# A change to a kernel

A Trainium2 kernel in raw Bass. Each change is traced through the code before it is run; then its result is given, and at the end why.

## The inputs

From the reference program:

~~~python
D_MODEL = 2048
BATCH = 1
SEQ = 256
DEPTH = 1
CHUNK = 64
HEAD_DIM = 64
A_Q_HEADS = D_MODEL // 2 // HEAD_DIM
A_KV_HEADS = A_Q_HEADS // 8
A_GROUP = A_Q_HEADS // A_KV_HEADS
A_WINDOW = 128
A_WINDOW_CHUNKS = A_WINDOW // CHUNK
B_HEADS = D_MODEL // 2 // HEAD_DIM
B_LEFT_CHUNKS = 8
B_REL_CLIP = 256
T5_BUCKETS = 32
T5_MAX_DIST = 128
D_FF = -(-8 * D_MODEL // (3 * 256)) * 256
A_QW = A_Q_HEADS * HEAD_DIM
A_KVW = A_KV_HEADS * HEAD_DIM
B_W = B_HEADS * HEAD_DIM
IN_COLS = A_QW + 2 * A_KVW + 3 * B_W + 2 * D_MODEL
EPS = 1e-6
NEG = -1e30
kernel_name = 'hybrid_swa_sink_chunk_relbias_block'
_drawn_inputs = setup_inputs
def setup_inputs(seed: int = 0) -> dict:
    key = jax.random.key(seed)
    ks = jax.random.split(key, 17)
    def nrm(k, shape, scale):
        return jax.random.normal(k, shape, jnp.float32) * scale
    return {
        'x': nrm(ks[0], (BATCH, SEQ, D_MODEL), 1.0),
        'norm_mix_g': 1.0 + nrm(ks[1], (DEPTH, D_MODEL), 0.02),
        'w_in': nrm(ks[2], (DEPTH, D_MODEL, IN_COLS), D_MODEL ** -0.5),
        'q_norm_a': 1.0 + nrm(ks[3], (DEPTH, HEAD_DIM), 0.02),
        'k_norm_a': 1.0 + nrm(ks[4], (DEPTH, HEAD_DIM), 0.02),
        'sink_a': nrm(ks[5], (DEPTH, A_Q_HEADS), 1.0),
        't5_bias': nrm(ks[6], (T5_BUCKETS, A_Q_HEADS), 0.3),
        'q_norm_b': 1.0 + nrm(ks[7], (DEPTH, HEAD_DIM), 0.02),
        'k_norm_b': 1.0 + nrm(ks[8], (DEPTH, HEAD_DIM), 0.02),
        'rel_bias_b': nrm(ks[9], (DEPTH, B_HEADS, 2 * B_REL_CLIP + 1), 0.3),
        'w_branch_a': nrm(ks[10], (DEPTH, A_QW, D_MODEL), A_QW ** -0.5),
        'w_branch_b': nrm(ks[11], (DEPTH, B_W, D_MODEL), B_W ** -0.5),
        'w_out': nrm(ks[12], (DEPTH, D_MODEL, D_MODEL), D_MODEL ** -0.5),
        'norm_ffn_g': 1.0 + nrm(ks[13], (DEPTH, D_MODEL), 0.02),
        'w_ffn_gate': nrm(ks[14], (DEPTH, D_MODEL, D_FF), D_MODEL ** -0.5),
        'w_ffn_up': nrm(ks[15], (DEPTH, D_MODEL, D_FF), D_MODEL ** -0.5),
        'w_ffn_down': nrm(ks[16], (DEPTH, D_FF, D_MODEL), D_FF ** -0.5),
    }
def setup_inputs(seed=0):
    import zlib
    import numpy as np
    out = dict(_drawn_inputs(seed))
    spreads = {}
    factors = {'norm_mix_g': 8.0,
     'q_norm_a': 8.0,
     'k_norm_a': 8.0,
     'sink_a': 8.0,
     'q_norm_b': 8.0,
     'k_norm_b': 8.0,
     'norm_ffn_g': 3.788}
    for name, (base, spread) in spreads.items():
        noise = np.random.default_rng([zlib.crc32(name.encode()), seed]).standard_normal(out[name].shape)
        drawn = base * np.exp(spread * noise) if base else spread * noise
        out[name] = __import__('jax').numpy.asarray(drawn.astype(out[name].dtype))
    for name, factor in factors.items():
        out[name] = (out[name] * factor).astype(out[name].dtype)
    return out
~~~

## The kernel

This version passes the check below. Parts that the changes do not touch are left out, as marked.

~~~python
from contextlib import ExitStack
import numpy as np
import concourse.bass as bass
from concourse import mybir
F32 = mybir.dt.float32
F32R = mybir.dt.float32r
ACT = mybir.ActivationFunctionType
ALU = mybir.AluOpType
AX = mybir.AxisListType
P = 128
COLS = 512
GROUP = COLS // P
HD = 64
PIECE_KT = 2
CHUNK_KT = 4
RAW_SLOTS = 4
SPLIT_SLOTS = 4
BIAS_SLOTS = 4
FF_BLOCKS = 4
DMA_RING = 2048
UNIT_KT = 4
UNIT = UNIT_KT * COLS
HI_SLOTS = 4
LO_SLOTS = 3
QUAD_SLOTS = 6
Q_STEPS = 48
B_STEPS = 24
B_QUADS = 5
EPS = 1e-6
NEG = -1e30
# ... lines 31 to 37 stand in the diff
    def __init__(self, kind, n, weight, row0, col0, cols, kts, lhs, kt0, pair):
        self.kind = kind
        self.n = n
        self.first = n == 0
        self.weight, self.row0, self.col0, self.cols = weight, row0, col0, cols
        self.kts, self.pieces = kts, kts // PIECE_KT
        self.lhs, self.kt0 = lhs, kt0
        self.pair = pair
        self.piece0 = 0
        self.chunk0 = 0
        self.set = None
        self.slot = 0
        self.done = 0
        self.prev = self.before = None
def plan(d, qa, kva, qb):
    kt = d // P
    kb = qa // P
    jobs = []
    turn = [0]
    def job(kind, n, weight, row0, col0, cols, kts, lhs, kt0, pair=None):
        if pair is None:
            pair = turn[0]
            turn[0] ^= 1
        jobs.append(Job(kind, n, weight, row0, col0, cols, kts, lhs, kt0, pair))
        return jobs[-1]
    b0 = qa + 2 * kva
    ga0 = b0 + 3 * qb
    job("qk", 0, "w_in", 0, 0, COLS, kt, "x", 0)
    job("kv", 0, "w_in", 0, qa, 2 * kva, kt, "x", 0)
    front = len(jobs)
    for n in range(2, d // COLS):
        job("ga", n, "w_in", 0, ga0 + n * COLS, COLS, kt, "x", 0, 0)
    for n in range(2):
        job("gb", n, "w_in", 0, ga0 + d + n * COLS, COLS, kt, "x", 0, 0)
    after = len(jobs)
# ... lines 73 to 95 left out
        j.before = last_of.get(j.pair)
# ... lines 97 to 258 left out
        if loads[i].name == "N3" and loads[i + 1].name == "22":
            loads[i], loads[i + 1] = loads[i + 1], loads[i]
    def last_use(load):
        p = load.panel
        return {"11": lambda: p.unit["M4"].index - 0.5, "12": lambda: p.unit["M7"].index,
                "22": lambda: p.index("M3", "M7"), "21": lambda: p.unit["M4"].index}.get(
                    load.name, lambda: p.unit[load.name].index)()
    for load in loads:
        slot = min(range(slots), key=lambda i: first_free[i] if held[i] is None else last_use(held[i]))
        load.slot = slot
        if held[slot] is not None:
            load.freed = ("sum", held[slot].panel) if held[slot].name == "11" else ("lo", last_use(held[slot]))
        held[slot] = load
        count[slot] += 1
        load.panel.slot[load.name] = slot
        load.panel.landed[load.name] = 16 * count[slot]
    freed = [("sum", load.panel) if load.name == "11" else ("lo", last_use(load)) for load in held]
    return loads, freed
def bucket_runs(buckets=32, max_dist=128):
    rel = np.arange(REL) - ORIGIN
    nb = buckets // 2
    exact = nb // 2
    n = np.abs(rel)
    large = exact + (np.log(np.maximum(n, 1) / exact) / np.log(max_dist / exact) * (nb - exact)).astype(np.int32)
    bucket = ((rel > 0) * nb + np.where(n < exact, n, np.minimum(large, nb - 1))).tolist()
    rising = [ORIGIN + 1, exact - 1, nb + 1, exact - 1]
    runs, i = [], 0
    while i < REL:
        if i == rising[0]:
            runs.append(tuple(rising))
            i += rising[1]
            continue
        count = next((c for c in range(1, REL - i) if bucket[i + c] != bucket[i]), REL - i)
        runs.append((i, count, bucket[i], 1))
# ... lines 293 to 299 stand in the diff
    NB = D // COLS
    QA, QB = w_branch_a.shape[1], w_branch_b.shape[1]
    KVA = (w_in.shape[2] - QA - 3 * QB - 2 * D) // 2
    HA = QA // HD
    KVH = KVA // HD
    PAIRS = QA // P
    NATT = 2 * PAIRS
    NH = COLS // HD
    NG = 2 * KT + 4
    HP = P // 2
    assert T == 2 and KVA == P and QA == QB and t5_heads.shape[0] == HA and S == 4 * HD
    jobs, after_branch = plan(D, QA, KVA, QB)
    PIECES = jobs[-1].piece0 + jobs[-1].pieces
    Q0 = jobs[2].piece0 - Q_STEPS
    HALVES = ((("qk", 1), ("qk", 2)), (("qk", 3), ("qk", 4)), (("qk", 5), ("v", 1)),
              (("ga", 0), ("ga", 1)))
    first_v, heads = plan_heads(KT, HALVES, Q0)
    q_units = [u for panel in heads for u in panel.order]
    q_loads, q_freed = plan_loads(q_units, [2 * RAW_SLOTS + 2 * slot + 2 for slot in range(RAW_SLOTS)] + [0, 1])
    last_q_slots = dict(zip(q_units[-10:], ((2, 2), (1, 0), (0, 1), (2, 2), (1, 0), (0, 1), (2, 2), (1, 0), (0, 1), (2, 2))))
    q_hi_free, q_lo_free = plan_splits(q_units, 0, Q0, 0, q_units[-8:], None, last_q_slots)
    B0 = after_branch.piece0 - B_STEPS
    gates, branches = plan_branch(KT, QA // P, B0, len(heads))
    b_units = [u for panel in branches for u in panel.order]
    b_loads, b_freed = plan_loads(b_units, [B0 - 2 * RAW_SLOTS + 2 * slot + 2 for slot in range(RAW_SLOTS)] + [B0 + 1])
    last_slots = dict(zip(b_units[-4:], ((3, 1), (2, 0), (0, 2), (3, 0))))
    b_hi_free, b_lo_free = plan_splits(b_units, B0, B0, B0 + 4, (), B0 + 4, last_slots)
    third_out, outs = plan_out(KT, len(heads) + len(branches), PIECES)
    last_out, panels = plan_panels(KT, w_ffn_gate.shape[2] // COLS, NB, PIECES + len(outs.order), outs.n + 1)
    units = outs.order + [u for panel in panels for u in panel.order]
    loads, _ = plan_loads(units, [PIECES - 2 * RAW_SLOTS + 2 * slot + 2 for slot in range(RAW_SLOTS)] + [0, 1])
    H_SETS = 1 + max(j.set for j in jobs if j.set is not None)
    SETS = H_SETS + NB
    last_bb = jobs[-1]
    plan_splits(units, PIECES, PIECES, None, own={outs.order[0]: (HI_SLOTS, LO_SLOTS), outs.order[1]: (HI_SLOTS + 1, LO_SLOTS + 1)},
                spare=after_branch.piece0)
    assert PIECES % SPLIT_SLOTS == 0 and jobs[2].piece0 % SPLIT_SLOTS == 0 and B0 % SPLIT_SLOTS == 0
    weights = {"w_in": w_in, "w_branch_a": w_branch_a, "w_branch_b": w_branch_b, "w_out": w_out,
               "w_ffn_gate": w_ffn_gate, "w_ffn_up": w_ffn_up, "w_ffn_down": w_ffn_down}
    ATT_PIECE0 = next(j.piece0 for j in jobs if j.kind == "ga")
    with ExitStack() as ctx:
        top = [nc.sbuf_base + (-nc.sbuf_base) % 64]
        def take(nbytes):
            offset = top[0]
            top[0] += nbytes + (-nbytes) % 32
            return offset
        def at(name, shape, dt, offset):
            return nc.alloc_sbuf_tensor_at(name, shape, dt, offset=offset)
        def sb(name, shape, dt=F32):
            return at(name, shape, dt, take(int(np.prod(shape[1:])) * 4))
        def sem(name):
            return ctx.enter_context(nc.semaphore(name))
        o_raw = take(RAW_SLOTS * CHUNK_KT * COLS * 4)
        raw = at("raw", [P, RAW_SLOTS, CHUNK_KT * COLS], F32, o_raw)
        o_oT_hi = take(KT * S * 4)
        oT_hi = at("oT_hi", [P, KT, S], F32R, o_oT_hi)
        o_w_hi = take(SPLIT_SLOTS * PIECE_KT * COLS * 4)
        w_hi = at("w_hi", [P, SPLIT_SLOTS, PIECE_KT * COLS], F32R, o_w_hi)
        o_oT_lo = take(KT * S * 4)
        oT_lo = at("oT_lo", [P, KT, S], F32R, o_oT_lo)
        o_w_lo = take(SPLIT_SLOTS * PIECE_KT * COLS * 4)
        w_lo = at("w_lo", [P, SPLIT_SLOTS, PIECE_KT * COLS], F32R, o_w_lo)
        quad = [at(f"quad{i}", [P, UNIT], F32, o_raw + i * UNIT * 4) for i in range(QUAD_SLOTS - 1)]
        quad.append(at(f"quad{QUAD_SLOTS - 1}", [P, UNIT], F32, o_oT_lo))
        u_hi = [at(f"u_hi{i}", [P, UNIT], F32R, o_w_hi + (i - 1) * UNIT * 4) for i in range(HI_SLOTS - 1)]
        u_lo = [at(f"u_lo{i}", [P, UNIT], F32R, o_w_lo + (i - 1) * UNIT * 4) for i in range(LO_SLOTS)]
        assert o_raw + (QUAD_SLOTS - 1) * UNIT * 4 <= o_w_hi - UNIT * 4 and o_oT_lo + UNIT * 4 <= o_w_lo - UNIT * 4
        o_xT_hi = take(KT * S * 4)
        o_xT_lo = take(KT * S * 4)
        xT_hi = at("xT_hi", [P, KT, S], F32R, o_xT_hi)
        xT_lo = at("xT_lo", [P, KT, S], F32R, o_xT_lo)
# ... lines 371 to 386 stand in the diff
        os_lo = at("os_lo", [P, 4, COLS], F32R, o_att + 4 * COLS * 4)
        o_sums = at("o_sums", [P, 4, COLS], F32, o_att + 4 * COLS * 4)
        o_blocks = at("o_blocks", [P, 4, COLS], F32, o_att)
        b_quad = quad[0:RAW_SLOTS] + [at(f"quad_b{RAW_SLOTS}", [P, UNIT], F32, o_att + 2 * UNIT * 4)]
        u_lo_b = at("u_lo_b", [P, UNIT], F32R, o_att + 3 * UNIT * 4)
        o_v = take(T * (QB + KVA) * 4)
        v_b = at("v_b", [P, T, QB], F32, o_v)
        v_a = at("v_a", [P, T, KVA], F32, o_v + T * QB * 4)
        t5_sb = at("t5_sb", [HA, t5_heads.shape[1]], F32, o_v)
        table_sb = at("table_sb", [HA, REL], F32, o_v + t5_heads.shape[1] * 4)
        o_bias = take(BIAS_SLOTS * 2 * 2 * P * 4)
        bias = at("bias", [P, BIAS_SLOTS, 2, 2 * P], F32, o_bias)
        bias_hi = at("bias_hi", [P, UNIT], F32R, o_bias)
        still = at("still", [P, P], F32, o_bias)
        u_hi_b = at("u_hi_b", [P, UNIT], F32R, o_v + UNIT * 4)
        h = at("h", [P, T, D], F32, o_v)
        fs_hi = at("fs_hi", [P, 4, COLS], F32R, o_v)
        fs_lo = at("fs_lo", [P, 4, COLS], F32R, o_v + 4 * COLS * 4)
        fs = at("fs", [P, 4, COLS], F32, o_v + 4 * COLS * 4)
        o_gate = take(T * D * 4)
        gate_a = [at(f"gate_a{n}", [P, T, COLS], F32, o_gate + place * T * COLS * 4) for n, place in enumerate((1, 0, 2, 3))]
        ms_lo = at("ms_lo", [P, 4, COLS], F32R, o_gate)
        ms = at("ms", [P, 4, COLS], F32, o_gate)
        xs_hi = at("xs_hi", [P, 4, COLS], F32R, o_gate)
        xs_lo = at("xs_lo", [P, 4, COLS], F32R, o_gate + 4 * COLS * 4)
        xs = at("xs", [P, 4, COLS], F32, o_gate + 4 * COLS * 4)
        part = at("part", [P, T, 2 * COLS], F32, o_gate)
        o_stage = take(4 * 2 * 3 * P * 4)
        prob = at("prob", [P, 2, 2, 3 * P], F32, o_stage)
        probT = at("probT", [P, 2, 2, 3 * P], F32, o_stage + 2 * 2 * 3 * P * 4)
        side_a = at("side_a", [P, T, COLS], F32, o_stage)
        side_b = at("side_b", [P, T, COLS], F32, o_stage + T * COLS * 4)
        staged = at("staged", [P, T, COLS], F32, o_stage + 2 * T * COLS * 4)
        evac = at("evac", [P, T, COLS], F32, o_stage)
        u_hi_stage = at("u_hi_stage", [P, UNIT], F32R, o_stage)
        b_m5 = at("b_m5", [P, GROUP, P], F32, o_stage + UNIT * 4)[:]
        u_hi.append(at(f"u_hi{HI_SLOTS - 1}", [P, UNIT], F32R, o_stage + T * COLS * 4))
        o_ms_hi = take(4 * COLS * 4)
        ms_hi = at("ms_hi", [P, 4, COLS], F32R, o_ms_hi)
# ... lines 426 to 434 stand in the diff
        x_rs = sb("x_rs", [P, T])
        h_ss = sb("h_ss", [P, T, NB])
        h_sum = sb("h_sum", [P, T])
        h_ms = sb("h_ms", [P, T])
        h_warm = sb("h_warm", [P, NB])
        h_rs = sb("h_rs", [P, T])
        q_ss = sb("q_ss", [P, T * NH])
        q_ms = sb("q_ms", [P, T * NH])
        q_rs = sb("q_rs", [P, T * NH])
        top_logit = sb("top_logit", [P, 2, 4])
        minus_top = sb("minus_top", [P, 2, 4])
        row_sum = sb("row_sum", [P, 2, 4])
        sink_gap = sb("sink_gap", [P, 2, 4])
        sink_exp = sb("sink_exp", [P, 2, 4])
        denom = sb("denom", [P, 2, 4])
        inv = sb("inv", [P, 2, 4])
        assert top[0] <= nc.sbuf_usable_end
        table = nc.dram_tensor("bias_table_a", [HA, REL], F32, kind="Internal").ap()
        bank = [ctx.enter_context(nc.psum_tensor(f"bank{i}", [P, COLS], F32)) for i in range(8)]
        S_BANK, T_BANK = 4, 6
        first_x_landed = sem("first_x_landed")
        half_w_landed = [sem(f"half_w_landed{i}") for i in range(FINE_PIECES)]
        half_hi_ready = sem("half_hi_ready")
        half_x_hi_ready = sem("half_x_hi_ready")
        half_xT_ready = sem("half_xT_ready")
        first_landed = [sem(f"first_landed{i}") for i in range(KT // PIECE_KT)]
        landed = [sem(f"landed{i}") for i in range(RAW_SLOTS)]
        early_hi_ready = sem("early_hi_ready")
        early_lo_ready = sem("early_lo_ready")
        hi_ready = sem("hi_ready")
        lo_ready = sem("lo_ready")
# ... lines 466 to 472 stand in the diff
        h_landed = sem("h_landed")
        ident_ready = sem("ident_ready")
        masks_ready = sem("masks_ready")
        gq_ready = sem("gq_ready")
        table_made = sem("table_made")
        still_ready = sem("still_ready")
        pool_step = sem("pool_step")
        dve_step = sem("dve_step")
        x_ss_ready = sem("x_ss_ready")
        x_rs_ready = sem("x_rs_ready")
        h_ss_ready = sem("h_ss_ready")
        h_sum_ready = sem("h_sum_ready")
        h_rs_ready = sem("h_rs_ready")
        x_hi_ready = sem("x_hi_ready")
        scaled_ready = sem("scaled_ready")
        scaled_hi = sem("scaled_hi")
        xT_ready = sem("xT_ready")
        heads_ready = sem("heads_ready")
        q_ss_ready = sem("q_ss_ready")
        q_rs_ready = sem("q_rs_ready")
        heads_normed = sem("heads_normed")
        turned = sem("turned")
        qk_ready = sem("qk_ready")
        v_ready = sem("v_ready")
        scores_ready = sem("scores_ready")
        scores_read = sem("scores_read")
        top_ready = sem("top_ready")
        exp_ready = sem("exp_ready")
        prob_ready = sem("prob_ready")
        prob_turned = sem("prob_turned")
        probT_ready0 = sem("probT_ready0")
        probT_ready1 = sem("probT_ready1")
        o_summed = sem("o_summed")
        o_hi = sem("o_hi")
# ... lines 507 to 619 left out
        def e_bank(panel):
            return bank[3 if panel.kind == "ba" else 3 + 2 * (bank_turn(panel) % 2)]
        x_view = x[0].rearrange("(t p) d -> p t d", p=P)
        block = ctx.enter_context(nc.Block())
        @block.sync
        def _(sp):
            out_view = out[0].rearrange("(t p) d -> p t d", p=P)
            def quad_freed(freed):
                if freed[0] == "sum":
                    sp.wait_ge(sum_ready, sums(freed[1], "Z"))
                else:
                    sp.wait_ge(lo_ready, freed[1] + 1)
            def load_chunk(j, q):
                c = j.chunk0 + q
                slot = c % RAW_SLOTS
                if c < 2 * RAW_SLOTS:
                    sp.wait_ge(lo_ready, 2 * (c - RAW_SLOTS) + 2)
                elif c < 3 * RAW_SLOTS:
                    quad_freed(q_freed[slot])
                elif c < after_branch.chunk0:
                    sp.wait_ge(lo_ready, Q_STEPS + 2 * (c - RAW_SLOTS) + 2)
                elif c < after_branch.chunk0 + RAW_SLOTS:
                    quad_freed(b_freed[slot])
                else:
                    sp.wait_ge(lo_ready, Q_STEPS + B_STEPS + 2 * (c - RAW_SLOTS) + 2)
                w = weights[j.weight]
                rows = slice(j.row0 + q * CHUNK_KT * P, j.row0 + (q + 1) * CHUNK_KT * P)
                src = w[0, rows, bass.ds(j.col0, j.cols)].rearrange("(k p) n -> p k n", p=P)
                dst = raw[:, slot, 0:CHUNK_KT * j.cols].rearrange("p (k n) -> p k n", n=j.cols)
                sp.dma_start(dst, src).then_inc(landed[slot], 16)
            def load_first(j, k):
                width = PIECE_KT * P
                cs = slice(k * width, (k + 1) * width)
                kts = slice(k * PIECE_KT, (k + 1) * PIECE_KT)
# ... lines 654 to 660 stand in the diff
                if k < FINE_PIECES:
                    if k:
                        sp.dma_start(dst[:, 0], src[:, 0]).then_inc(half_w_landed[k], 16)
                    sp.dma_start(dst[:, 1], src[:, 1]).then_inc(first_landed[k], 16)
                else:
                    sp.dma_start(dst, src).then_inc(first_landed[k], 16)
            def load_bias(i):
                b, n = i % 2, i // 2
                slot = i % BIAS_SLOTS
                if i >= BIAS_SLOTS:
                    sp.wait_ge(scores_read, i - BIAS_SLOTS + 1)
                if b:
                    src, pitch, origin = rel_bias_b, rel_bias_b.shape[2], (rel_bias_b.shape[2] - 1) // 2 - ORIGIN
                    parts = ((0, 0, 4 * HD), (HP, 0, 3 * HD))
                else:
                    src, pitch, origin = table, REL, 0
                    parts = ((0, 2 * HD, 2 * HD), (HP, HD, 2 * HD))
                for p0, key0, keys in parts:
                    rows = bass.AP(src.tensor, src.offset + 2 * n * pitch + origin + p0 + key0,
                                   [[1, HP], [pitch, 2], [1, keys]])
                    sp.dma_start(bias[p0:p0 + HP, slot, :, key0:key0 + keys], rows).then_inc(bias_landed[slot], 16)
            def load_quad(load):
                panel, name, slot, freed = load.panel, load.name, load.slot, load.freed
                if freed is None and panel.stage is q_stage:
                    if slot < RAW_SLOTS:
                        sp.wait_ge(lo_ready, 2 * RAW_SLOTS + 2 * slot + 2)
                elif freed is None and panel.stage is b_stage:
                    if slot < RAW_SLOTS:
                        sp.wait_ge(lo_ready, B0 - 2 * RAW_SLOTS + 2 * slot + 2)
                    else:
                        sp.wait_ge(piece_used, B0)
                elif freed is None:
                    if slot < RAW_SLOTS:
                        sp.wait_ge(lo_ready, PIECES - 2 * RAW_SLOTS + 2 * slot + 2)
                    else:
                        sp.wait_ge(piece_used, after_branch.piece0)
# ... lines 697 to 704 left out
                elif panel.kind == "gb":
                    w, row0, col0 = w_in, load.kt0 * P, QA + 2 * KVA + 3 * QB + D + panel.col * COLS
# ... lines 707 to 718 left out
                sp.dma_start(panel.stage.quad[slot][:].rearrange("p (k n) -> p k n", n=COLS), src).then_inc(panel.stage.landed[slot], 16)
# ... lines 720 to 725 left out
            def do_job(j):
# ... lines 727 to 738 left out
                for q in range(j.pieces // 2):
# ... lines 740 to 744 left out
                    if j is jobs[1] and q == 1:
                        for t in range(T):
                            sp.dma_start(x_rows[:, t, :], x_view[:, t, :]).then_inc(rows_landed, 16)
                    i = att_step(j, 2 * q, 4)
                    if i >= 0 and i // 2 < NATT:
                        if i == 0:
                            sp.wait_ge(table_stored, 16)
                            sp.wait_ge(masks_ready, 1)
                        load_bias(i // 2)
            run(sp, do_job)
            for c, load in enumerate(loads):
                if c > 1:
                    load_quad(load)
                if c == H_AFTER:
                    sp.wait_ge(merged, NB)
                    sp.dma_start(h[:], x_view).then_inc(h_landed, 16)
# ... lines 761 to 763 left out
            sp.wait_ge(piece_used, last_gu.index("M3", "M7") + 1)
            sp.wait_ge(out_added0, 16 * (last.down - last.col))
            sp.wait_ge(out_added1, 16 * (last.down - last.col))
            sp.dma_start(part[:], out_view[:, :, cs]).then_inc(part_landed, 16)
            sp.wait_ge(tail_ready, 2)
            sp.dma_start(out_view[:, :, cs][:, :, 0:COLS], part[:, :, 0:COLS]).then_inc(out_stored, 16)
            sp.wait_ge(tail_ready, 3)
            sp.dma_start(out_view[:, 0, cs][:, COLS:], part[:, 0, COLS:]).then_inc(out_stored, 16)
            for q in range(2):
                right = slice(COLS + q * COLS // 2, COLS + (q + 1) * COLS // 2)
                sp.wait_ge(tail_ready, 4 + q)
                sp.dma_start(out_view[:, 1, cs][:, right], part[:, 1, right]).then_inc(out_stored, 16)
            sp.wait_ge(out_added0, 16 * last.down)
            sp.wait_ge(out_added1, 16 * last.down)
            sp.wait_ge(out_stored, 64)
        @block.gpsimd
        def _(pool):
# ... lines 781 to 791 left out
            for first, count, bucket, buckets in runs:
                src = t5_sb[:, bucket:bucket + buckets]
                nc.gpsimd.tensor_copy(table_sb[:, first:first + count],
                                      src if buckets == count else src.to_broadcast([HA, count])).then_inc(table_made, 1)
# ... lines 796 to 801 left out
            rsqrt(x_rs[:], x_ms[:], x_ss[:], D, T, x_rs_ready)
# ... lines 803 to 837 left out
            for panel in panels:
                sum_q(panel)
                if panel.i == 0:
                    store_h(NB - 1)
                    pool.wait_ge(h_sum_ready, 1)
                    rsqrt(h_rs[:], h_ms[:], h_sum[:], D, T, h_rs_ready)
# ... lines 844 to 848 left out
        def _(act):
# ... lines 850 to 870 left out
            def fine_piece_hi(j, k):
# ... lines 872 to 874 left out
                act.wait_ge(first_x_landed if k == 0 else x_landed[k], 16)
                A(xT_hi[:, kt, :], x_turned[:, kt, :], ACT.Copy, scale=g_col[:, kt:kt + 1]).then_inc(half_x_hi_ready, 1)
# ... lines 877 to 880 left out
                A(xT_hi[:, kt + 1, :], x_turned[:, kt + 1, :], ACT.Copy, scale=g_col[:, kt + 1:kt + 2]).then_inc(x_hi_ready, 1)
                act.wait_ge(first_landed[k], 16)
                A(dst[:, COLS:], src[:, COLS:], ACT.Copy).then_inc(hi_ready, 1)
            def gained_to_hi(i):
                act.wait_ge(x_landed[i], 16)
                for c in range(2):
                    kt = 2 * i + c
                    ins = A(xT_hi[:, kt, :], x_turned[:, kt, :], ACT.Copy, scale=g_col[:, kt:kt + 1])
# ... lines 889 to 901 left out
            def turned_to_heads(n, kind, col):
# ... lines 903 to 905 left out
                for t in range(T):
                    if kind == "kv":
                        dst, kvs = kT_a[:, :, tokens(t)], KVH
                        scale = g_col[:, 2 * KT + 1:2 * KT + 2]
                    else:
# ... lines 911 to 915 left out
                        else:
                            scale = g_col[:, 2 * KT + 3:2 * KT + 4]
                    A(dst, bank[T_BANK + t][:, 0:kvs * P].rearrange("p (k s) -> p k s", k=kvs), ACT.Copy,
                      scale=scale).then_inc(qk_ready, 1)
            def head_out(n, t, src):
                if n:
                    act.wait_ge(heads_normed, n)
                cols = src.shape[1]
# ... lines 924 to 949 left out
                if a % 4 == 3:
                    if i + 2 == NATT:
                        split_o(i)
                    copy_probT(i + 1)
            def gate_out(j):
                gate, ready = (gate_a, ga_ready) if j.kind == "ga" else (gate_b, gb_ready)
                act.wait_ge(piece_used, j.piece0 + j.pieces)
                out_of_psum(j, lambda t: gate[j.n][:, t, :], slice(0, COLS)).then_inc(ready, 1)
            def follow(j, k, pieces):
                if j.kind in ("ga", "gb") and k == (1 if (j.kind, j.n) == ("ga", 1) else 3):
                    gate_out(j)
                if j.kind == "ba" and k < 2:
                    open_early_gb(k)
                if j.kind == "bb" and k == (5 if pieces > 4 else 3):
                    turned_to_hi(j, mT_hi, j.n)
                if j.kind == "bb" and j.n == 2 and k == 0:
                    act.wait_ge(ms_summed, 1)
                    A(ms_hi[:], ms[:], ACT.Copy).then_inc(ms_hi_ready, 1)
            def exp_scores(i):
                s = i % 2
                act.wait_ge(top_ready, i + 1)
                for e in range(2):
                    for t in range(T):
                        v = scores_of(prob[:, s], e, t)
                        q = 2 * e + t
                        A(v, v, ACT.Exp, bias=minus_top[:, s, q:q + 1],
                          accum_out=row_sum[:, s, q:q + 1]).then_inc(exp_ready, 1)
                A(sink_exp[:, s, :], sink_gap[:, s, :], ACT.Exp).then_inc(exp_ready, 1)
            def copy_probT(i):
                act.wait_ge(prob_turned, i + 1)
                A(probT[:, i % 2, 0, :], bank[T_BANK][:, 0:3 * P], ACT.Copy).then_inc(probT_ready0, 1)
            def split_o(i):
                act.wait_ge(o_summed, i + 1)
                A(oT_hi[:, (i % 2) * PAIRS + i // 2, :], out_bank(i)[:, 0:S], ACT.Copy).then_inc(o_hi, 1)
# ... lines 984 to 994 stand in the diff
                if j is after_branch:
                    do_branch()
                for k in range(j.pieces):
                    if j.prev is None and k < FINE_PIECES:
                        fine_piece_hi(j, k)
                        continue
                    if j.prev is None:
                        gained_to_hi(k)
                    split_hi(j, k)
                    if j.prev is jobs[0] and k in (3, 5):
                        t = (3, 5).index(k)
                        act.wait_ge(rows_landed, 16 * T)
                        A(x_rows[:, t, :], x_rows[:, t, :], ACT.Square,
                          accum_out=x_ss[:, t:t + 1]).then_inc(x_ss_ready, 1)
                    if j in jobs[-3:-1] and k == 3:
                        early_unit_hi(jobs[-3:-1].index(j))
                    a = att_step(j, k, SPLIT_SLOTS)
                    if a % 4 == 3 and 0 <= a < B0 - ATT_PIECE0:
                        attend(a)
                    if j.prev is not None:
                        follow(j.prev, k, j.pieces)
                    if a % 4 == 3 and 0 <= a < B0 - ATT_PIECE0:
                        exp_scores(2 * (a // 4) + 2)
                    if a % 4 != 3 and 0 <= a < B0 - ATT_PIECE0:
                        attend(a)
            def unit_hi(u):
                panel, st, slot = u.panel, u.panel.stage, u.panel.slot[u.raw]
                if u.name in ("M5", "M6", "M4"):
                    act.wait_ge(sum_ready, sums(panel, {"M5": "P", "M6": "R", "M4": "Z"}[u.name]))
                elif u.name == "M7":
                    act.wait_ge(q_summed, 16 * (panel.n + 1))
                else:
                    act.wait_ge(st.landed[slot], panel.landed[u.raw])
                if u.hi_after:
                    act.wait_ge(piece_used, u.hi_after)
                if st is f_stage and u.hi == HI_SLOTS - 1:
                    act.wait_ge(xT_ready, KT // PIECE_KT + NB)
# ... lines 1032 to 1288 left out
        def _(dve):
# ... lines 1290 to 1305 left out
            def fine_piece_lo(k):
                kt = k * PIECE_KT
                dve.wait_ge(half_x_hi_ready, k + 1)
                V.scalar_tensor_tensor(xT_lo[:, kt, :], x_turned[:, kt, :], g_col[:, kt:kt + 1], xT_hi[:, kt, :].bitcast(F32),
                                       ALU.mult, ALU.subtract).then_inc(half_xT_ready, 1)
                dve.wait_ge(x_hi_ready, k + 1)
                V.scalar_tensor_tensor(xT_lo[:, kt + 1, :], x_turned[:, kt + 1, :], g_col[:, kt + 1:kt + 2],
                                       xT_hi[:, kt + 1, :].bitcast(F32), ALU.mult, ALU.subtract).then_inc(xT_ready, 1)
            def gained_to_lo(i):
                dve.wait_ge(x_hi_ready, i + 1)
                for c in range(2):
                    kt = 2 * i + c
                    ins = V.scalar_tensor_tensor(xT_lo[:, kt, :], x_turned[:, kt, :],
                                                 g_col[:, kt:kt + 1], xT_hi[:, kt, :].bitcast(F32),
                                                 ALU.mult, ALU.subtract)
                ins.then_inc(xT_ready, 1)
            def scale_h(n, sets):
                dve.wait_ge(turned, sets)
                if n:
                    dve.wait_ge(xT_ready, KT // PIECE_KT + n)
                g0 = KT + n * GROUP
                for t in range(T):
                    ins = V.tensor_tensor(by_group(staged[:, t, :]), by_group(bank[T_BANK + t][:]),
                                          g_col[:, g0:g0 + GROUP, None].to_broadcast([P, GROUP, P]), ALU.mult)
# ... lines 1330 to 1413 left out
            def softmax_top(i):
# ... lines 1415 to 1421 left out
                for e in range(2):
                    for t in range(T):
                        q = 2 * e + t
                        tile = bias[:, i % BIAS_SLOTS, e, :] if t else bias[:, i % BIAS_SLOTS, e, P:2 * P]
                        start = NEG if b else sink[:, 2 * n + e:2 * n + e + 1]
# ... lines 1427 to 1434 left out
                else:
                    V.tensor_tensor(sink_gap[:, s, :].rearrange("p (e t) -> p e t", t=T),
                                    sink[:, 2 * n:2 * n + 2, None].to_broadcast([P, 2, T]),
# ... lines 1438 to 1443 left out
                in_order(V.reciprocal(inv[:, s, :], denom[:, s, :]))
                for e in range(2):
                    for t in range(T):
                        v = scores_of(prob[:, s], e, t)
                        V.tensor_scalar(v, v, inv[:, s, 2 * e + t:2 * e + t + 1], None, ALU.mult)\
                            .then_inc(prob_ready, 1)
            def copy_probT(i):
                dve.wait_ge(prob_turned, i + 1)
                V.tensor_copy(probT[:, i % 2, 1, :], bank[T_BANK + 1][:, 0:3 * P]).then_inc(probT_ready1, 1)
            def split_o(i):
                dve.wait_ge(o_hi, i + 1)
                at_kt = (i % 2) * PAIRS + i // 2
                V.tensor_tensor(oT_lo[:, at_kt, :], out_bank(i)[:, 0:S], oT_hi[:, at_kt, :].bitcast(F32),
                                ALU.subtract).then_inc(o_ready, 1)
            def attend(a):
                i = 2 * (a // 4)
                if a % 4 == 0:
                    if i < NATT:
                        softmax_top(i)
                        softmax_top(i + 1)
                    else:
                        split_o(i - 1)
                if a % 4 == 1:
                    if i:
                        split_o(i - 2)
                        split_o(i - 1)
                    softmax_scale(i)
                    if i == 0:
                        softmax_scale(1)
                if a % 4 == 2:
                    copy_probT(i)
                    if i:
                        softmax_scale(i + 1)
                if a % 4 == 3:
# ... lines 1478 to 1484 stand in the diff
                if j is after_branch:
                    do_branch()
                for k in range(j.pieces):
                    if j.prev is None and k < FINE_PIECES:
                        fine_piece_lo(k)
                    elif j.prev is None:
                        gained_to_lo(k)
                    split_lo(j, k)
                    if j is jobs[1]:
                        if k == 1:
                            x_block(0, 0, 0)
                        if k == 2:
                            x_block(1, 0, 1)
                        if k == 3:
                            x_block(3, 1, 1)
                        if k == 4:
                            x_block(2, 1, 0)
                            x_form(2)
                        if k == 5:
                            x_form(0)
                        if k == 6:
                            x_form(1)
                        if k == 7:
                            x_form(3)
                    if j.prev is None and k == 6:
                        for b in range(2):
                            V.tensor_scalar(gq[:, b:b + 1], g_col[:, 2 * KT + 2 * b:2 * KT + 2 * b + 1],
                                            float(HD) ** -0.5, None, ALU.mult).then_inc(gq_ready, 1)
                    if j in jobs[-3:-1] and k == 3:
                        early_unit_lo(jobs[-3:-1].index(j))
                    if j.prev is not None:
                        follow(j.prev, k, j.pieces)
                    if j is last_bb and k == 3:
                        sum_p(outs)
# ... lines 1519 to 1563 left out
            def x_block(form, group, t):
                V.tensor_tensor(by_group(blocks[:, form, :]), xT_hi[:, groups(group), tokens(t)].bitcast(F32),
                                xT_lo[:, groups(group), tokens(t)].bitcast(F32), ALU.add).then_inc(dve_step, 1)
                steps[0] += 1
            def x_form(form):
                dve.wait_ge(dve_step, steps[0])
                if form == 2:
                    ins = V.tensor_tensor(xs[:, 2, :], blocks[:, 0, :], blocks[:, 1, :], ALU.subtract)
                if form == 0:
                    ins = V.tensor_tensor(xs[:, 0, :], blocks[:, 1, :], blocks[:, 3, :], ALU.subtract)
                if form == 1:
                    ins = V.scalar_tensor_tensor(xs[:, 1, :], xs[:, 2, :], -1.0, blocks[:, 3, :], ALU.mult, ALU.subtract)
                if form == 3:
                    ins = V.tensor_tensor(xs[:, 3, :], xs[:, 1, :], blocks[:, 2, :], ALU.add)
# ... lines 1578 to 1727 left out
            def hidden_lo(panel):
                top = [bank[T_BANK + t][:] for t in range(T)]
                first = panel.block_slot == 0
                dve.wait_ge(rows_hi, T * NB + hidden_turned(panel) + (1 if first else T))
                if first:
# ... lines 1733 to 1740 left out
                for t in range(1 if first else T):
# ... lines 1742 to 1782 left out
            def first_unit(u):
# ... lines 1784 to 1806 left out
                if u.name == "M2":
                    dve.wait_ge(piece_used, last_out.unit[f"O{KT // UNIT_KT - 1}"].index + 1)
# ... lines 1809 to 1869 left out
        def _(pe):
# ... lines 1871 to 1889 left out
            def scores(i):
                b, n = i % 2, i // 2
                if i == 0:
                    pe.wait_ge(qk_ready, T * (3 * PAIRS // GROUP + 1))
# ... lines 1894 to 1898 left out
                for t in (1, 0):
                    for e in range(2):
                        rows = slice(e * HD, (e + 1) * HD)
                        keys = slice(0, (t + 1) * P)
                        k = qT[rows, 2 * PAIRS + n, keys] if b else kT_a[rows, 2 * n // (HA // KVH), keys]
                        dst = scores_bank(i, e)[:, 0:2 * P] if t else scores_bank(i, e)[:, 2 * P:3 * P]
                        ins = M(dst, qT[rows, b * PAIRS + n, tokens(t)], k, start=True, stop=True)
# ... lines 1906 to 1918 left out
            def values(i):
# ... lines 1920 to 1925 left out
                for e in range(2):
                    rows = slice(e * HD, (e + 1) * HD)
                    v, col = (v_b, (2 * n + e) * HD) if b else (v_a, 2 * n // (HA // KVH) * HD)
# ... lines 1929 to 1934 left out
            def operand_ready(j, kt):
                g = kt // GROUP
                if j.kind == "bb" and j.first and g == 0:
# ... lines 1938 to 1971 left out
            spin(SPINS)
# ... lines 1973 to 2019 left out
            def rows_of(tiles, kt0, t):
                hi, lo = tiles
# ... lines 2022 to 2139 left out
            def left_ready(panel, group):
                if panel.kind == "gu":
                    pe.wait_ge(xT_ready, KT // PIECE_KT + group + 1)
# ... lines 2143 to 2166 left out
            def out_unit(u):
                pe.wait_ge(hi_ready, u.index + 1)
                first = 4 if u.panel is last_out else 2
# ... lines 2170 to 2174 left out
                for t in range(T):
                    ins = product(u, bank[first + t], *rows_of((mT_hi, mT_lo), u.kt0, t), u.kt0 == 0)
# ... lines 2177 to 2265 left out
                    pe.wait_ge(e_seeded, panel.n + 1)
                    if u is panels[-1].order[-1]:
                        half = COLS // 2
                        product(u, bank[T_BANK], *own(panel, u.kt0, 1), True, 0, half).then_inc(e_left_summed, 1)
                        pe.wait_ge(e_left_added, 1)
                        ins = product(u, bottom(panel), *own(panel, u.kt0, 1), False, half, half)
                    else:
                        ins = product(u, bottom(panel), *own(panel, u.kt0, 1), False)
                ins.then_inc(piece_used, 1)
            for u in outs.order:
                (out_unit if u.name[0] == "U" else outs_unit)(u)
                if u.name == "M2":
                    turn_set(last_bb)
                if u.name == "N3":
                    turn_h(0)
                if u.name == "U2":
                    turn_h(1)
            for u in panels[0].order:
                if u.name[0] == "O":
                    out_unit(u)
                else:
                    unit(u)
                if u.name == "M1":
                    turn_h(NB - 2)
                if u.name == "M2":
                    turn_h(NB - 1)
            for panel in panels[1:]:
                for u in panel.order:
                    unit(u)
                    if u.name == "M2" and panel.prev.kind == "gu":
                        turn_hidden(panel.prev)
_INS = ["x", "w_in", "rel_bias_b", "w_branch_a", "w_branch_b", "w_out",
        "w_ffn_gate", "w_ffn_up", "w_ffn_down"]
# ... lines 2299 to 2309 stand in the diff
    import concourse.bacc as bacc
# ... lines 2311 to 2317 stand in the diff
        args.append(nc.dram_tensor(f"in_{name}", a.shape, mybir.dt.from_np(a.dtype), kind="ExternalInput").ap())
    out = nc.dram_tensor("out", inputs["x"].shape, F32, kind="ExternalOutput").ap()
    build(nc, *args, out)
    r = run_bass_kernel_spmd(nc, [arrays], core_ids=[0])
    return r.results[0]["out"]
~~~

## The check

Each version is built for the chip and then run in the instruction-level simulator with its race detector on. The run must end, and the outputs must be finite and agree with the reference within bounds. A version can fail by a data race, a semaphore race, a deadlock, NaN or inf, wrong values, a read of memory that it has not written, or a refusal by the build. The simulator fills memory that was never written with NaN and refuses most reads of bytes that still belong to an earlier tile. The race detector takes semaphore waits and drains, with what follows from them, as order. Queue order serves between TensorE's matmuls and transposes, except in the row-tile case below; on another engine it does not order a compute instruction's write after an earlier compute instruction's read, whatever the distance. It also counts as data races, when nothing orders them, two engines on one PSUM bank and 32-partition quadrant, reads included; two matmuls from different row tiles of one tiling mode into one bank and quadrant; and two Pool instructions in which different Q7 cores both read or both write the same 16 partitions, the cores being counted from each operand's start partition. A wait on an engine's compute instruction covers its earlier compute instructions. Most reads of SBUF or PSUM bytes last written under another tensor's name are refused, padding included.

## Change 1, to the kernel above

~~~diff
--- before.py
+++ after.py
@@ -31,7 +31,7 @@
 REL = 384
 ACT_TAILS = ((28, 29, 30), (31,), (32,))
 DVE_TAILS = ((29, 30), (31,), (32,))
-SPINS = 10
+SPINS = 8
 FINE_PIECES = 3
 ORIGIN = 255
 class Job:
@@ -293,7 +293,7 @@
         i += count
     return runs
 def build(nc, x, w_in, rel_bias_b, w_branch_a, w_branch_b, w_out, w_ffn_gate, w_ffn_up, w_ffn_down,
-          xT, gains, t5_heads, out):
+          xT, head, t5_heads, out):
     _, S, D = x.shape
     T = S // P
     KT = D // P
@@ -371,16 +371,23 @@
         x21 = at("x21", [P, KT, S], F32, o_xT_hi)[:, 0:GROUP, P:2 * P]
         m5 = at("m5", [P, KT, S], F32, o_xT_hi)[:, 0:GROUP, P:2 * P]
         f21 = at("f21", [P, KT, S], F32, o_xT_lo)[:, 0:GROUP, P:2 * P]
+        ng = NG + HA + -(NG + HA) % 8
+        o_gains = take(ng * 4)
         o_att = take(2 * KT * S * 4)
+        assert o_att == o_gains + ng * 4
+        gains_x = at("gains_x", [P, ng + KT * S], F32, o_gains)
+        g_col = gains_x[:, 0:ng]
+        sink = g_col[:, NG:NG + HA]
         qT = at("qT", [P, 3 * PAIRS, S], F32, o_att)
         kT_a = at("kT_a", [P, KVH, S], F32, o_att + 3 * PAIRS * S * 4)
         mT_hi = at("mT_hi", [P, KT, S], F32R, o_att)
         mT_lo = at("mT_lo", [P, KT, S], F32R, o_att + KT * S * 4)
-        x_rows = at("x_rows", [P, T, D], F32, o_att)
+        x_rows = at("x_rows", [P, T, D], F32, o_att + KT * S * 4)
         fT_hi = at("fT_hi", [P, KT, S], F32R, o_att)
         fT_lo = at("fT_lo", [P, KT, S], F32R, o_att + KT * S * 4)
         blocks = at("blocks", [P, 4, COLS], F32, o_att + 2 * PAIRS * S * 4)
-        x_turned = at("x_turned", [P, KT, S], F32, o_att + KT * S * 4)
+        x_turned = gains_x[:, ng:].rearrange("p (k s) -> p k s", k=KT)
+        first_x = gains_x[:, 0:ng + S]
         q_m5 = at("q_m5", [P, GROUP, P], F32, o_att + (3 * PAIRS + KVH) * S * 4)[:]
         assert (3 * PAIRS + KVH) * S + GROUP * P <= 2 * KT * S
         os_hi = at("os_hi", [P, 4, COLS], F32R, o_att)
@@ -426,9 +433,7 @@
         gate_b = [at(f"gate_b{n}", [P, T, COLS], F32, (o_ms_hi if n < 2 else o_v) + n % 2 * T * COLS * 4) for n in range(NB)]
         m21 = sb("m21", [P, GROUP, P])
         ident = sb("ident", [P, P])
-        g_col = sb("g_col", [P, NG + HA])
         gq = sb("gq", [P, 2])
-        sink = g_col[:, NG:NG + HA]
         minus_half = sb("minus_half", [P, T * NH])
         x_ss = sb("x_ss", [P, T])
         x_ms = sb("x_ms", [P, T])
@@ -466,7 +471,6 @@
         piece_used = sem("piece_used")
         x_landed = [sem(f"x_landed{i}") for i in range(KT // PIECE_KT)]
         rows_landed = sem("rows_landed")
-        g_landed = sem("g_landed")
         t5_landed = sem("t5_landed")
         table_stored = sem("table_stored")
         bias_landed = [sem(f"bias_landed{i}") for i in range(BIAS_SLOTS)]
@@ -654,7 +658,7 @@
                 src = weights[j.weight][0, cs, bass.ds(j.col0, j.cols)].rearrange("(k p) n -> p k n", p=P)
                 dst = raw[:, k // 2, k % 2 * PIECE_KT * COLS:(k % 2 + 1) * PIECE_KT * COLS].rearrange("p (k n) -> p k n", n=COLS)
                 if k == 0:
-                    sp.dma_start(x_turned[:, 0, :], xT[0][:, 0]).then_inc(first_x_landed, 16)
+                    sp.dma_start(first_x, head).then_inc(first_x_landed, 16)
                     sp.dma_start(x_turned[:, 1, :], xT[0][:, 1]).then_inc(x_landed[0], 16)
                 else:
                     sp.dma_start(x_turned[:, kts, :], xT[k]).then_inc(x_landed[k], 16)
@@ -984,11 +988,9 @@
             last_gate = jobs[jobs.index(after_branch) - 1]
             first = jobs[0]
             act.dma_start(raw[:, 0, 0:COLS], weights[first.weight][0, 0:P, bass.ds(first.col0, COLS)]).then_inc(half_w_landed[0], 16)
-            act.dma_start(g_col[:], gains).then_inc(g_landed, 16)
             act.dma_start(t5_sb[:], t5_heads).then_inc(t5_landed, 16)
             act.wait_ge(ident_ready, 1)
             A(sink_gap[:, 0, :], ident[:, 0:4], ACT.Copy)
-            act.wait_ge(g_landed, 16)
             def do_job(j):
                 if j is jobs[2]:
                     do_heads()
@@ -1478,7 +1480,7 @@
                     if i + 2 == NATT:
                         split_o(i)
                     copy_probT(i + 1)
-            dve.wait_ge(g_landed, 16)
+            dve.wait_ge(first_x_landed, 16)
             def do_job(j):
                 if j is jobs[2]:
                     do_heads()
@@ -2299,11 +2301,13 @@
 def by_k_tile(x):
     s, d = x.shape
     return np.ascontiguousarray(x.T.reshape(d // (PIECE_KT * P), PIECE_KT, P, s).transpose(0, 2, 1, 3))
-def gain_columns(inputs):
+def gains_and_first(inputs, first):
     tiles = [inputs[name][0].reshape(-1, P).T for name in ("norm_mix_g", "norm_ffn_g")]
     pairs = [np.tile(inputs[name][0], 2)[:, None] for name in ("q_norm_a", "k_norm_a", "q_norm_b", "k_norm_b")]
     sink = [np.broadcast_to(inputs["sink_a"][0], (P, inputs["sink_a"].shape[-1]))]
-    return np.ascontiguousarray(np.concatenate(tiles + pairs + sink, axis=1))
+    gains = np.concatenate(tiles + pairs + sink, axis=1)
+    gains = np.pad(gains, ((0, 0), (0, -gains.shape[1] % 8)))
+    return np.ascontiguousarray(np.concatenate([gains, first.reshape(P, -1)], axis=1))
 def t5_by_head(inputs):
     return np.ascontiguousarray(inputs["t5_bias"].T)
 def kernel(**inputs):
@@ -2311,7 +2315,8 @@
     from concourse.bass_utils import run_bass_kernel_spmd
     nc = bacc.Bacc("TRN2", target_bir_lowering=False, num_devices=1, dynamic_dma_scratch_size=DMA_RING)
     arrays, args = {}, []
-    laid_out = {"xT": by_k_tile(inputs["x"][0]), "gains": gain_columns(inputs), "t5_heads": t5_by_head(inputs)}
+    xT = by_k_tile(inputs["x"][0])
+    laid_out = {"xT": xT, "head": gains_and_first(inputs, xT[0][:, 0]), "t5_heads": t5_by_head(inputs)}
     for name in _INS + list(laid_out):
         a = laid_out[name] if name in laid_out else np.ascontiguousarray(inputs[name])
         arrays[f"in_{name}"] = a
~~~

### Trace

1. Hunks in order.
- `SPINS` goes from 10 to 8 (`spin(SPINS)` on TensorE).
- `build` takes `head` in place of `gains`.
- Layout: new `o_gains` ahead of `o_att`; `gains_x`, with `g_col`, `sink`, `x_turned` and `first_x` as views of it. `x_turned` moves from `o_att + KT*S*4` to `o_att`, and `x_rows` from `o_att` to `o_att + KT*S*4`. `blocks`, `qT` and `kT_a` stay.
- The old `g_col` buffer and its `sink` view go.
- Semaphore `g_landed` goes.
- `load_first`, k = 0: one DMA `first_x <- head` on `first_x_landed`.
- ACT: the gains DMA and its wait go.
- DVE: the wait on `g_landed` becomes a wait on `first_x_landed`.
- Host: `gains_and_first` pads the gains and appends k-tile 0 of x; `laid_out` follows.

2. Numbers. D = 2048, S = 256, T = 2, KT = 16, PAIRS = 8, HA = 16, KVH = 2, NG = 36. NG + HA = 52; `-(52) % 8` is 4 in Python, so `ng` = 56. The host pads 52 by 4 to 56 and appends 256 columns, giving 312; `first_x = gains_x[:, 0:ng + S]` is 312 columns. Both sides agree. `take(224)` is a multiple of 32, so `o_att == o_gains + ng * 4` holds. The buffer grows from 208 bytes rounded to 224 to 224 exactly, so space is unchanged.

3. Is `g_col` written under its own name before reads? It is a view of `gains_x`, and the `first_x` DMA writes that name. ACT reads it first in `fine_piece_hi`, after `act.wait_ge(first_x_landed if k == 0 else x_landed[k], 16)`; k = 0 comes first on ACT, so the later scales are covered. DVE waits with `dve.wait_ge(first_x_landed, 16)` before `do_job`. `A(sink_gap[:, 0, :], ident[:, 0:4], ACT.Copy)` does not read the gains. One DMA raises the semaphore to 16, so the count closes.

4. `x_turned` in its new place. k-tile 0 comes with `first_x`, k-tile 1 with `x_landed[0]`, the others with `x_landed[k]`, all under `gains_x`. The rearrangement `p (k s)` with k = 16 gives the same strides as before. No suspicion stays here for the loads.

5. Map of the att region, as byte offsets from `o_att`.
- `x_turned`: 0 to 16384.
- `x_rows`: 16384 to 32768. Row tile t = 0 is D*4 = 8192 bytes, so 16384 to 24576; t = 1 is 24576 to 32768.
- `blocks`: offset `2 * PAIRS * S * 4` = 2*8*256*4 = 16384, size 4*512*4 = 8192, so 16384 to 24576.
- `qT`: 0 to 24576; `kT_a`: 24576 to 28672 or less.

Before the change `blocks` lay on `x_turned`, whose reads belong to jobs[0], while `x_rows` lay at 0 to 16384. Now `blocks` covers exactly the bytes of `x_rows[:, 0, :]`. Question: are the two live at the same time?

6. Writers and readers of `x_rows`. Sync, in jobs[1] at q = 1: `sp.dma_start(x_rows[:, t, :], x_view[:, t, :]).then_inc(rows_landed, 16)`. ACT, in jobs[1] (`j.prev is jobs[0]`) at k = 3 and 5: `act.wait_ge(rows_landed, 16 * T)`, then `A(x_rows[:, t, :], x_rows[:, t, :], ACT.Square, ...)`, a read and an in-place write. At k = 3 it handles t = 0, the shared bytes.

7. Writers and readers of `blocks`. DVE, in jobs[1]: k = 1 `x_block(0, 0, 0)`, k = 2 `x_block(1, 0, 1)`, k = 3 `x_block(3, 1, 1)`, k = 4 `x_block(2, 1, 0)` and `x_form(2)`, k = 5 to 7 the other forms. `x_block` is printed whole: it issues one `tensor_tensor` and has no wait. On the printed lines `x_form` waits only on `dve_step`. So both tenants use the 8192 bytes within the same job.

8. Does anything order them by another route? jobs[0] holds pieces 0 to 7, so jobs[1] is pieces 8 to 15, chunks 4 to 7. Chunk 5 is gated by `lo_ready >= 2*(5 - 4) + 2` = 4 on the printed `c < 2 * RAW_SLOTS` line. If that load comes before the rows DMAs on sync, these issue once piece 3 is split. DVE's first `x_block` is after `split_lo` of piece 9. Nothing on the sync side therefore makes the DMA wait for the blocks to be finished.

The other direction would need DVE to know the rows DMA complete, for instance by a wait on `rows_landed`, directly or through ACT. The body of `split_lo` is left out; it needs the hi part of its piece, so hi_ready 10 for piece 9 is the wait to expect. ACT's split of piece 9 is at its k = 1, before its `rows_landed` wait at k = 3. That increment brings no knowledge of the rows. Piece 9 itself lies in chunk 4, another DMA; the Trainium skill's DMA page says two DMAs are ordered by neither a shared queue nor a shared engine, only by the completion semaphore. So the DMA write of `x_rows[:, 0, :]` and the DVE write of `blocks[:, 0, :]` are unordered.

9. ACT against DVE. ACT's Square on t = 0 reads and writes 16384 to 24576 at its k = 3, after the split of piece 11. Could the split of piece 11 wait for DVE's k = 1? Slot reuse over `SPLIT_SLOTS = 4` calls for piece 7 to be used, not for the `x_block` after piece 9. In the other direction DVE's k = 1 to 3 need at most hi_ready 12, raised before the Square. These pairs are unordered too on the printed lines. Even with a lucky order the values break: `x_ss` would be taken over blocks, or `x_form` would read squared rows, under the wrong tensor name.

10. Other places. `x_turned` against `qT` at 0 to 16384: its reads end in jobs[0], while heads are written by `turned_to_heads` only after that job's product has been turned, so DVE's `xT_lo` of the job precedes. `x_rows` t = 1 against `kT_a`: Square at k = 5 of jobs[1] is earlier on ACT than the "kv" heads; the waits in `turned_to_heads` are left out, and this does not decide. `SPINS` changes only the number of warm-up products.

11. Weighing. The gains merge itself closes. Swapping `x_rows` and `x_turned` left `blocks` in place, on top of `x_rows[:, 0, :]`. The earliest conflict is two writes, the rows DMA and `x_block(0, 0, 0)`, with no wait between them on any schedule. The stale-name read in the Square or in `x_form` comes after that, and wrong values after both. A data race is expected; a refused read is the runner-up.

Verdict before the run: it fails with a data race (chance of passing: 4 in 100).

### Result

The version failed with a data race.

~~~text
RaceCondition: Single-core race (core 0)
WRITE(blocks_79) without proper synchronization with prior op WRITE(x_rows_76) that updates rows_landed to 16, but this WRITE only waited on rows_landed >= 0. The prior op is SDMA packets on HWDGE queue of SP (qSPDynamicHW) engines 0,1,2,3,4,5,6,7,8,9,10,11,12,13,14,15 (#21 on engine 0).
Prior Instruction I-175 :  SP DMACopy out=[dt.float32@x_rows_76_set:[[4096, 128], [1, 2048]]] in=[dt.float32@in_x_set:[[2048, 128], [1, 2048]]] queue=qSPDynamicHW mode=Copy oob_is_err=True cce_op=AluOpType.bypass single_packet=False ant_dge_precooked=True  update:S[rows_landed]+=16
Current Instruction I-2631 : DVE TensorTensor out=[dt.float32@blocks_79_set:[[2048, 128], [1, 512]]] in=[dt.float32@xT_hi_66_set:[[4096, 128], [256, 4], [1, 128]], dt.float32@xT_lo_67_set:[[4096, 128], [256, 4], [1, 128]]] op=AluOpType.add  update:S[dve_step]++1
~~~

## Trying a fix

Steps 5 to 8 found it. The message's earlier write, `x_rows_76` raising `rows_landed` to 16, is step 6's rows DMA; `blocks_79` is step 7's `x_block`, waiting for 0. Moving `blocks` to `o_att` restores its former place on `x_turned`'s first half, clear of `x_rows`.

~~~diff
--- before.py
+++ after.py
@@ -386,5 +386,5 @@
         fT_hi = at("fT_hi", [P, KT, S], F32R, o_att)
         fT_lo = at("fT_lo", [P, KT, S], F32R, o_att + KT * S * 4)
-        blocks = at("blocks", [P, 4, COLS], F32, o_att + 2 * PAIRS * S * 4)
+        blocks = at("blocks", [P, 4, COLS], F32, o_att)
         x_turned = gains_x[:, ng:].rearrange("p (k s) -> p k s", k=KT)
         first_x = gains_x[:, 0:ng + S]
~~~

`blocks` takes bytes 0 to 8192 and `x_rows` starts at 16384, so the reported writes part. The overlap with `x_turned` tiles 0 to 7 is as before the change. The new neighbour is `qT[:, 0:8]`, written from `do_heads` on; the DVE norm, likely issued after `x_form`, should order that. `x_rows` t = 1 now also meets `kT_a` and `q_m5`, whose writes likely follow the Square. No space is added. Chance of passing: 85 in 100.

The patched version passed the check.

The run confirms that moving `blocks` clears the reported fault and shows no second one; the patched version was not run on a chip. The patch cures the fault by removing the overlap: it adds no wait and gives up nothing of the change. The forecast's order against `qT`, `kT_a` and `q_m5` guessed at left-out lines. It also named `qT[:, 0:8]` as the one new neighbour of `blocks`, but `mT_hi`, `fT_hi`, `os_hi` and `o_blocks` start at `o_att` too; for these, only the simulator's pass speaks. Bytes 8192 to 16384, `o_att + PAIRS * S * 4`, would also clear `x_rows`; that place was not run.

## Why change 1 failed

The deciding rule comes from the check: writes to shared bytes by a DMA and by an engine need semaphore waits or drains, with what follows from them, to order them. In the passing kernel `x_rows` took bytes 0 to 16384, so `blocks` shared none with it; it lay on `x_turned`, whose printed reads end in jobs[0], and on other tenants such as `qT`.

A chip could be harmed (not run): the DMA can land over blocks or the reverse, and the Trainium skill gives only the completion semaphore as proof that a DMA has landed.

The trace in hindsight. Step 5 decided it with the byte map, and step 8 named the pair that the message shows. One sentence of step 9 goes too far: "Even with a lucky order the values break". If the rows DMA and the Square on t = 0 both finish before the first `x_block`, an order that the printed lines allow, `x_ss` and the blocks are both right; the fault is that nothing enforces that order.

Step 8 rested partly on the left-out body of `split_lo` and an expected wait of hi_ready 10; `rows_landed >= 0` in the message settles that no path from the rows DMA reached this `x_block`. Step 9's Square pairs, and the refused read, stay not run. Step 10's overlaps with `qT` and `kT_a`, the second of which it left open, are cleared for the simulator by the patched version, which keeps `x_turned` and `x_rows` at the new places.

To carry over. When a change moves buffers that are overlaid by hand at fixed offsets, recompute the byte range of every other tenant of the region, including those the diff leaves alone, and check that semaphore waits or drains order the users of each new overlap.
